# A change to a kernel

A Trainium2 kernel in raw Bass. Each change is traced through the code before it is run; then its result is given, and at the end why.

## The inputs

From the reference program:

~~~python
D_MODEL = 1024
BATCH = 1
SEQ = 256
DEPTH = 1
HG_HEADS = 8
HG_KEY_DIM = 128
HG_VAL_DIM = D_MODEL // HG_HEADS
HG_KEY = HG_HEADS * HG_KEY_DIM
HG_VAL = HG_HEADS * HG_VAL_DIM
HG_CHUNK = 64
SG_GROUPS = 8
SG_GROUP_DIM = 64
SG_WIDTH = SG_GROUPS * SG_GROUP_DIM
SG_CHUNK = 128
FFN_HIDDEN = ((8 * D_MODEL // 3 + 255) // 256) * 256
PLE_DIM = 256
EPS = 1e-6
IN_SPLITS = (HG_KEY, HG_KEY, HG_KEY, HG_VAL, HG_VAL, SG_WIDTH, SG_WIDTH, D_MODEL, D_MODEL)
N_IN = HG_KEY * 3 + HG_VAL * 2 + SG_WIDTH * 2 + D_MODEL * 2
HEAD_DIM_A = 64
N_HEADS_A = 8
WIDTH_A = N_HEADS_A * HEAD_DIM_A
DILATED_BRANCHES = ((128, 1), (512, 4), (2048, 16))
N_HEADS_B = 8
QK_NOPE_DIM = 64
QK_ROPE_DIM = 32
V_HEAD_DIM = 64
QK_HEAD_DIM_B = QK_NOPE_DIM + QK_ROPE_DIM
Q_LORA_RANK = 768
KV_LORA_RANK = 256
WIDTH_B = N_HEADS_B * V_HEAD_DIM
ROPE_THETA = 10000.0
MIX_WIDTH = WIDTH_A + WIDTH_B
D_FF = 4 * D_MODEL
REL_BUCKETS = 32
REL_MAX_DIST = 2048
Q_BLOCK = 128
IN_WIDTH = sum(IN_SPLITS_2)
def setup_inputs(seed=0):
    out = dict(first_inputs(seed))
    for name, value in second_inputs(seed + 1).items():
        if name != "x":
            out[name + "_2"] = value
    return out
def setup_inputs(seed=0):
    import zlib
    import numpy as np
    out = dict(_drawn_inputs(seed))
    spreads = {}
    factors = {'sg_ln_b': 5.306,
     'norm_mix_g_2': 5.322,
     'qnorm_a_g_2': 8.0,
     'knorm_a_g_2': 8.0,
     'cq_norm_g_2': 8.0,
     'ckv_norm_g_2': 8.0,
     'qnorm_b_g_2': 8.0,
     'knorm_b_g_2': 8.0,
     'norm_ffn_g_2': 5.669}
    for name, (base, spread) in spreads.items():
        noise = np.random.default_rng([zlib.crc32(name.encode()), seed]).standard_normal(out[name].shape)
        drawn = base * np.exp(spread * noise) if base else spread * noise
        out[name] = __import__('jax').numpy.asarray(drawn.astype(out[name].dtype))
    for name, factor in factors.items():
        out[name] = (out[name] * factor).astype(out[name].dtype)
    return out
~~~

## The kernel

This version passes the check below. Parts that the changes do not touch are left out, as marked.

~~~python
from contextlib import ExitStack
import numpy as np
import concourse.bass as bass
from concourse import mybir
F32 = mybir.dt.float32
F32R = mybir.dt.float32r
I32 = mybir.dt.int32
ALU = mybir.AluOpType
ACT = mybir.ActivationFunctionType
AX = mybir.AxisListType.X
P = 128
T = 256
D = 1024
DT = D // P
UNIT = 2048
RING = 3
SLOTS = 4
HEADS = 8
FFN = 2816
FFN2 = 4096
EPS = 1e-6
# ... lines 22 to 28 left out
PAIRS1 = FFN // 256
U_PG = U_F1 + 3 * PAIRS1
U_CQ = U_PG + 4
U_CKV, U_QA, U_KR, U_KA = U_CQ + 3, U_CQ + 4, U_CQ + 6, U_CQ + 7
U_VA, U_UK, U_UQ = U_CQ + 9, U_CQ + 11, U_CQ + 12
# ... lines 34 to 62 left out
def banks_of(u):
    if u in (U_WB, U_WB + 1, U_PLE) or U_UK <= u:
        return ()
    if U_F1 <= u < U_PG:
# ... lines 67 to 71 left out
    before, count = [], [0] * RING
    for u in range(UNITS):
        before.append(tuple(count))
        for b in banks_of(u):
            count[b] += 1
    return before
# ... lines 78 to 93 stand in the diff
    return (u - U_Q[0]) // 6 * 4 + (u - U_Q[0]) % 6 - 2
def before(kind, stage):
    stages = list(SIGNALS[kind])
    return sum(SIGNALS[kind][s] for s in stages[:stages.index(stage)])
def hgrn_schedule():
    steps = {}
    for g, first in enumerate((10, 18)):
        for lv in range(9):
            steps.setdefault(first + lv, []).append(("level", g, lv))
# ... lines 103 to 108 left out
def build_blocks(nc, w, xT, pT, par, cst, lvl, sgw, sgb, lnr, rel, oneh, maskb, pos, out):
    scratch = nc.dram_tensor("bias_scratch", [HEADS, 512], F32, kind="Internal").ap()
    ctx = ExitStack()
    with ctx:
# ... lines 113 to 115 left out
        def sem(name):
            if name not in sems:
                sems[name] = ctx.enter_context(nc.semaphore(name))
            return sems[name]
        whi = sb("whi", [P, SLOTS, UNIT], F32R)
        with nc.sbuf_tensor("raw", [P, SLOTS, UNIT], F32) as raw:
            pass
        wlo = sb("wlo", [P, SLOTS, UNIT], F32R)
        xh = sb("xh", [P, 20, T], F32R)
        xl = sb("xl", [P, 20, T], F32R)
# ... lines 126 to 131 left out
        rx = sb("rx", [P, 2, P])
        bcs = sb("bcs", [P, T])
        nt = sb("nt", [P, 4, 32])
        eps_s = sb("eps_s", [P, 4])
        rtok = sb("rtok", [P, len(NORMS), 4])
        gqk = sb("gqk", [P, 1])
        half_s = sb("half_s", [P, 4])
        nti = sb("nti", [P, 32], I32)
        rs = sb("rs", [P, 32])
        ps = [ctx.enter_context(nc.psum_tensor(f"ps{b}", [P, 512], F32)) for b in range(8)]
        def view(at, tiles, inner=T):
            return work[:, at * T:(at + tiles) * T].rearrange("p (n t) -> p n t", t=inner)
        def col(name, k=0, a=0, b=P):
            return par_s[a:b, PAR[name] + k:PAR[name] + k + 1]
        def two(ap):
            return ap.rearrange("p (a t) -> p a t", a=2)
        def alternating(pair, level, first, start=0, tokens=4 * T):
# ... lines 149 to 152 left out
        ident = cst_s[:, C_ID:C_ID + P]
# ... lines 154 to 158 left out
        sgw_s, sgb_s = view(64, 4, P), view(68, 2, P)
        vn = view(28, 4, 512)
        bout = view(84, 4)
        G = []
        for g in range(2):
            a = 28 * g
            G.append(dict(q=view(a, 4), Q=(view(a + 4, 4), view(a + 8, 4)),
                          K=(view(a + 12, 4), view(a + 16, 4)), F=(view(a + 20, 4), view(a + 24, 4)),
                          ksum=view(56 + 8 * g, 4), Kc=view(68 - 8 * g, 4),
                          S=work[:, (56 + 8 * g) * T:(64 + 8 * g) * T].rearrange("p (s h t) -> p s h t", s=2, t=T)))
        zi = view(72, 8, D)
        t1 = view(80, 4, 512)
        ga, zg, gb = view(4, 8), view(12, 8), view(20, 8)
        sqo = [view(56, 4), view(52, 4)]
        rxo = view(32, 8, P)
# ... lines 174 to 179 stand in the diff
        silu = work[:, 72 * T:74 * T]
        hid = [view(74, 2), view(76, 2), view(78, 2)]
        gated = work[:, 32 * T:34 * T]
        sgate = view(74, 4, 512)
        gtmp = work[:, 78 * T:80 * T]
        bias = view(0, 8)
        qa, ka = view(8, 4), view(12, 4)
        sqA, kxA = view(16, 8), view(16, 4, 512)
        va, vb = view(24, 4, 512), view(28, 4, 512)
        bcs2, rxc = view(56, 2), view(58, 2, P)
        c8, sqc, yc = view(32, 8), view(48, 8), view(64, 8)
        qb, kb, qsw, sqq, sqk = view(48, 8), view(56, 8), view(64, 8), view(72, 8), view(32, 8)
        kxB = view(32, 6, 96)
        ms, rh = (nt[:, 2 * i:2 * i + 2, :].rearrange("p a n -> p (a n)") for i in range(2))
# ... lines 194 to 206 left out
        def _(sp):
# ... lines 208 to 213 left out
            for u in range(1, UNITS):
                if u >= SLOTS:
                    sp.wait_ge(sem("unit_used"), u + 1 - SLOTS)
                sp.dma_start(raw[:, u % SLOTS, :], w[stored(u)]).then_inc(sem(f"raw_in{u % SLOTS}"), 16)
# ... lines 218 to 222 left out
        def _(pool):
# ... lines 224 to 229 left out
            nc.gpsimd.memset(half_s[:, :], -0.5).then_inc(sem("half"), 1)
            pool.wait_ge(sem("half"), 1)
            def token_factors(n):
                pool.wait_ge(sem("eps_added"), n + 1)
                w = 4 if NORMS[n] == "c" else 2
                nc.gpsimd.tensor_tensor(rtok[:, n, 0:w], eps_s[:, 0:w], half_s[:, 0:w], ALU.pow).then_inc(sem("rtok"), 1)
            token_factors(0)
            pool.wait_ge(sem("norm_stats"), before("st", "o") + 1)
            pool.dma_start(pT_s, pT).then_inc(sem("p_in"), 16)
            def residual(name, k):
                t = slice(2 * k, 2 * k + 2)
                pool.wait_ge(sem(name + "_y"), k + 1)
                nc.gpsimd.tensor_tensor(x[:, t, :], x[:, t, :], tmp2[:, t, :], ALU.add).then_inc(sem(name + "_xp"), 1)
            token_factors(1)
# ... lines 244 to 255 stand in the diff
            pool.wait_ge(sem("bvec"), 1)
            pool.dma_start(scratch, bvec[0:HEADS, 0, :]).then_inc(sem("scr_out"), 16)
# ... lines 258 to 265 stand in the diff
                nc.gpsimd.tensor_tensor(rh[:, a:a + n], ms[:, a:a + n], half_s[:, 0:1].broadcast_to([P, n]), ALU.pow)\
                    .then_inc(sem(name + "_fac"), 1)
                pool.wait_ge(sem(name + "_fac"), 1)
            def rotate(j):
                pool.wait_ge(sem("uq_ev"), j + 1)
                q_, w_ = qb[64:96, 2 * j:2 * j + 2, :], qsw[64:96, 2 * j:2 * j + 2, :]
# ... lines 272 to 274 left out
                nc.gpsimd.tensor_tensor(q_, q_, w_, ALU.add).then_inc(sem("q_rot"), 1)
                pool.wait_ge(sem("q_rot"), j + 1)
            head_factors("sa", 0, 32)
            pool.wait_ge(sem("rope"), 1)
            head_factors("sk", 32, 16)
            for j in range(4):
                rotate(j)
# ... lines 282 to 288 stand in the diff
            def split_hi(u):
                slot = u % SLOTS
                act.wait_ge(sem(f"raw_in{slot}"), 16 * (u // SLOTS + (slot > 0)))
                A(whi[:, slot, :], raw[:, slot, :], ACT.Copy).then_inc(sem("hi_ready"), 1)
            def ahead(u):
                if u + RING < UNITS:
                    split_hi(u + RING)
            def filled(u):
                act.wait_ge(sem("unit_used"), u + 1)
            def evac(u, outs, func, b=None, **kw):
                b = u % RING if b is None else b
                src = two(ps[b][:, :]) if len(outs.shape) == 3 else ps[b][:, :]
                return A(outs, src, func, **kw).then_inc(sem(f"evac{b}"), 1)
# ... lines 302 to 307 left out
            def gained_hi(name, gain, dst, k):
                for t in (2 * k, 2 * k + 1):
                    ins = A(xh[:, dst + t, :], x[:, t, :], ACT.Copy, scale=col(gain, t))
                ins.then_inc(sem("act_hi"), 1)
            def activated(u, dst, func, source=None, last=True, **kw):
                act.wait_ge(sem(f"evac{u % RING}"), FILLS[u][u % RING] + 1)
                ins = A(dst, dst if source is None else source, func, **kw)
                if last:
                    ins.then_inc(sem("z_act"), 1)
            def bc_copy(name):
                act.wait_ge(sem("norm_bc"), before("bc", name) + 1)
                A(bcs[:, :], ps[7][:, T:2 * T], ACT.Copy).then_inc(sem("norm_bcs"), 1)
# ... lines 320 to 323 left out
            for half in range(2):
                cols = slice(half * UNIT // 2, (half + 1) * UNIT // 2)
                act.wait_ge(sem(f"raw_half{half}"), 16)
                A(whi[:, 0, cols], raw[:, 0, cols], ACT.Copy).then_inc(sem(("first_hi", "hi_ready")[half]), 1)
# ... lines 328 to 331 left out
            for k in range(2):
                A(sq1[:, 4 * k:4 * k + 4, :], x[:, 4 * k:4 * k + 4, :], ACT.Square).then_inc(sem("norm_sq"), 1)
# ... lines 334 to 339 left out
            act.wait_ge(sem("rtok"), 1)
# ... lines 341 to 348 left out
            def both_ways(g, lv):
# ... lines 350 to 354 left out
                A(kc, alternating(G[g]["K"], lv, 0), ACT.Copy).then_inc(sem("Kc"), 1)
            def hgrn_act(kind, g, lv):
                H = G[g]
                if kind == "level" and (g, lv) == (1, 1):
                    both_ways(g, lv)
                if kind == "level" and lv in (0, 8):
                    act.wait_ge(sem(f"lv_mm{g}"), lv + 1)
                    for s in range(2):
                        cols = (s if lv == 0 else 1 - s) * P
                        A(H["S"][:, s, :, cols:cols + P], ps[3 + 2 * g + s][:, :].rearrange("p (h t) -> p h t", h=4),
                          ACT.Copy).then_inc(sem(f"lv_copy{g}"), 1)
                if kind == "pv":
                    act.wait_ge(sem(f"pv_mm{g}"), 1)
                    for s in range(2):
                        src = ps[3 + 2 * g + s][:, :].rearrange("p (h t) -> p h t", h=2)
                        A(H["q"][:, 2 * s:2 * s + 2, :], src, ACT.Copy)
                        A(sqo[g][:, 2 * s:2 * s + 2, :], src, ACT.Square).then_inc(sem(f"o_sq{g}"), 1)
            for u in range(4, 32):
# ... lines 373 to 376 left out
                if u < U_ZI:
                    g, r = divmod(u - 4, 6)
                    part, m = divmod(r, 2)
                    H = G[g]
                    if part == 0:
                        activated(u, H["q"][:, 2 * m:2 * m + 2, :], ACT.Silu)
                    else:
# ... lines 384 to 386 left out
                        A(K_, K_, ACT.Sigmoid, scale=-1.0).then_inc(sem("z_k"), 1)
                        act.wait_ge(sem("lb"), 1)
                        act.wait_ge(sem("z_k"), k_index(u) + 1)
                        for h in (2 * m, 2 * m + 1):
# ... lines 391 to 393 left out
                            ins = A(H["K"][part - 1][:, h, :], H["K"][part - 1][:, h, :], ACT.Copy, scale=lb[:, 2, c:c + 1])
                        ins.then_inc(sem("gates"), 1)
# ... lines 396 to 407 left out
                if u == 7:
                    act.wait_ge(sem("b_out"), 1)
                    A(xh[:, 16:20, :], bout, ACT.Copy).then_inc(sem("b_hi"), 1)
                if u == U_GB + 1:
                    split_x("a", afull, 8, 2, 1)
            def merged_hi(m):
                act.wait_ge(sem("act_y"), before("y", "m") + m + 1)
                A(xh[:, 2 * m:2 * m + 2, :], merged[:, 2 * m:2 * m + 2, :], ACT.Copy).then_inc(sem("act_hi"), 1)
# ... lines 416 to 422 left out
            for m in range(4):
                u = U_WOUT + m
                filled(u)
                A(sq2[:, 2 * m:2 * m + 2, :], two(ps[u % RING][:, :]), ACT.Square).then_inc(sem("mix_sq"), 1)
                for t in range(2):
                    ins = A(mix[:, 2 * m + t, :], ps[u % RING][:, t * T:(t + 1) * T], ACT.Copy, scale=col("mix_post", 2 * m + t))
                ins.then_inc(sem(f"evac{u % RING}"), 1)
                ahead(u)
                if m == 1:
                    act.wait_ge(sem("p_in"), 16)
                    A(xh[:, 16:18, :], pT_s, ACT.Copy).then_inc(sem("p_hi"), 1)
            for k in range(4):
# ... lines 435 to 439 left out
                A(sq3[:, 2 * k:2 * k + 2, :], x[:, 2 * k:2 * k + 2, :], ACT.Square).then_inc(sem("norm_sq"), 1)
            ahead(U_PLE)
            filled(U_PLE)
            for b in range(4):
                A(plx[:, 2 * b:2 * b + 2, :], two(ps[3 + b][:, :]), ACT.Copy).then_inc(sem("ple_copy"), 1)
# ... lines 445 to 447 left out
            def hidden_hi(j, hidden_name, tile, slot_h):
                act.wait_ge(sem(hidden_name + "_y"), j + 1)
                A(xh[:, tile:tile + 2, :], hid[slot_h], ACT.Copy).then_inc(sem(hidden_name + "_hi"), 1)
            split_hi(U_F1 + RING)
            split_hi(U_F1 + 1 + RING)
            bc_copy("n3")
            silu_pair(0)
            hidden_hi(0, "hid", 0, 0)
            for j in range(1, PAIRS1):
# ... lines 457 to 459 left out
                split_hi(u + 1 + RING)
                hidden_hi(j, "hid", 2 * (j % 2), j % 2)
                split_hi(u + 2 + RING)
            for b in range(4):
                if b < 3:
# ... lines 465 to 480 stand in the diff
                filled(u)
                evac(u, sgate[:, m % 2, :], ACT.Sigmoid)
                if m < 3:
                    ahead(u)
                act.wait_ge(sem("pg_x"), m + 1)
                gained_hi("n5", "mix2", 8, m)
                A(sq3[:, 2 * m:2 * m + 2, :], x[:, 2 * m:2 * m + 2, :], ACT.Square).then_inc(sem("norm_sq"), 1)
            ahead(U_PG + 3)
            def evacuated(u):
                act.wait_ge(sem(f"evac{u % RING}"), FILLS[u][u % RING] + 1)
            def latents_sq(m):
                evacuated(U_CQ + m)
                A(sqc[:, 2 * m:2 * m + 2, :], c8[:, 2 * m:2 * m + 2, :], ACT.Square).then_inc(sem("c_sq"), 1)
# ... lines 494 to 497 left out
            def latents_hi(i):
                k = LATENTS[i]
                act.wait_ge(sem("act_y"), before("y", "c") + i + 1)
                A(xh[:, 2 * k:2 * k + 2, :], yc[:, 2 * k:2 * k + 2, :], ACT.Copy).then_inc(sem("act_hi"), 1)
# ... lines 502 to 508 left out
            act.wait_ge(sem("norm_bc"), before("bc", "c") + 1)
            A(bcs2[:, :, :], two(ps[7][:, :]), ACT.Copy).then_inc(sem("norm_bcs"), 1)
# ... lines 511 to 524 left out
            act.wait_ge(sem(f"evac{U_KR % RING}"), FILLS[U_KR][U_KR % RING] + 1)
            act.wait_ge(sem("act_lo"), before("lo", "c") + 4)
            A(sqk[64:96, :, :], kr[64:96, 0:1, :].broadcast_to([32, HEADS, T]), ACT.Square).then_inc(sem("kr_sq"), 1)
# ... lines 528 to 537 left out
            def softmax_exp(p):
                act.wait_ge(sem("head_max"), p + 1)
                for hh in range(2):
                    for s in range(2):
                        sl = slice(0, P) if s == 0 else slice(P, 384)
                        k = 2 * hh + s
                        A(probs[:, 2 * (p % 2) + hh, sl], probs[:, 2 * (p % 2) + hh, sl], ACT.Exp,
                          bias=smx[:, p % 2, 1, k:k + 1], accum_out=smx[:, p % 2, 2, k:k + 1]).then_inc(sem("head_exp"), 1)
            def probs_copy(p):
                act.wait_ge(sem("head_tr"), p + 1)
                for hh in range(2):
                    A(probsT[:, 2 * (p % 2) + hh, :], ps[5 + hh][:, 0:384], ACT.Copy).then_inc(sem("head_trc"), 1)
            def heads_hi(p):
                act.wait_ge(sem("head_pv"), p + 1)
                A(xh[:, 8 + p, :], ps[7][:, 0:T], ACT.Copy).then_inc(sem("head_mh"), 1)
            def keys_evac(j):
# ... lines 554 to 558 left out
                hs = slice(2 * j, 2 * j + 2)
                A(sqk[0:64, hs, :], src, ACT.Square)
                A(kb[0:64, hs, :], src, ACT.Copy, scale=col("kb", 0, 0, 64)).then_inc(sem("uk_ev"), 1)
            def queries_evac(j):
# ... lines 563 to 565 left out
                    filled(U_UQ + 2)
                b = j % RING
                src = ps[b][0:96, :].rearrange("p (h t) -> p h t", h=2)
                hs = slice(2 * j, 2 * j + 2)
                A(qsw[64:96, hs, :], ps[b][96:128, :].rearrange("p (h t) -> p h t", h=2), ACT.Copy)
                A(sqq[0:96, hs, :], src, ACT.Square)
# ... lines 572 to 578 stand in the diff
                keys_evac(j)
            ahead(U_VA + 1)
            probs_copy(0)
            softmax_exp(1)
            ahead(U_UK)
            heads_hi(0)
# ... lines 585 to 603 left out
            for m in range(4):
                act.wait_ge(sem("wo_x"), 4 + m + 1)
                gained_hi("n6", "ffn2", 0, m)
                A(sq3[:, 2 * m:2 * m + 2, :], x[:, 2 * m:2 * m + 2, :], ACT.Square).then_inc(sem("norm_sq"), 1)
            ahead(U_WO + 3)
            def relu_pair(j, u, bank):
                act.wait_ge(sem("unit_used"), u + 1)
# ... lines 611 to 624 left out
        def _(dve):
            V = nc.vector
            chained = [0]
            def count(ins):
                chained[0] += 1
                ins.then_inc(sem("dve_chain"), 1)
            def link(ins):
                count(ins)
                dve.wait_ge(sem("dve_chain"), chained[0])
            def split_lo(u):
                slot = u % SLOTS
# ... lines 636 to 641 left out
            def evacuated(u):
                b = u % RING
                dve.wait_ge(sem(f"evac{b}"), FILLS[u][b] + 1)
# ... lines 645 to 654 left out
            def norm_factors(name, n, w=2):
                dve.wait_ge(sem("norm_stats"), before("st", name) + 1)
                V.tensor_scalar(eps_s[:, 0:w], ps[7][:, 0:w], EPS, None, ALU.add).then_inc(sem("eps_added"), 1)
                dve.wait_ge(sem("rtok"), n + 1)
                V.tensor_copy((rx if w == 2 else rxc)[:, :, :], rtok[:, n, 0:w].unsqueeze(2).broadcast_to([P, w, P])).then_inc(sem("norm_factors"), 1)
            def fold(sq):
                for n in (4, 2, 1):
                    ins = V.tensor_tensor(sq[:, 0:n, :], sq[:, 0:n, :], sq[:, n:2 * n, :], ALU.add)
                    if n > 1:
                        link(ins)
                ins.then_inc(sem("folded"), 1)
            def fold_pair(sq, k):
                if k:
                    link(V.tensor_tensor(sq[:, 0:2, :], sq[:, 0:2, :], sq[:, 2 * k:2 * k + 2, :], ALU.add))
                if k == 3:
                    V.tensor_tensor(sq[:, 0, :], sq[:, 0, :], sq[:, 1, :], ALU.add).then_inc(sem("folded"), 1)
            def gained_lo(name, gain, dst, k):
                dve.wait_ge(sem("act_hi"), before("hi", name) + k + 1)
                for t in (2 * k, 2 * k + 1):
                    ins = V.scalar_tensor_tensor(xl[:, dst + t, :], x[:, t, :], col(gain, t), xh[:, dst + t, :].bitcast(F32),
                                                 ALU.mult, ALU.subtract)
                ins.then_inc(sem("act_lo"), 1)
            def factors_by_tile(n):
                return bcs[:, :].unsqueeze(1).broadcast_to([P, n, T])
            def scaled(u, dst):
                dve.wait_ge(sem("unit_used"), u + 1)
                V.tensor_tensor(dst, two(ps[u % RING][:, :]), factors_by_tile(2), ALU.mult).then_inc(sem(f"evac{u % RING}"), 1)
# ... lines 682 to 702 left out
            dve.wait_ge(sem("norm_sq"), 2)
# ... lines 704 to 740 left out
            def tree_update(g, lv):
                H = G[g]
# ... lines 743 to 756 left out
            def hgrn_dve(kind, g, lv):
                H = G[g]
# ... lines 759 to 777 left out
            for u in range(2, 32):
# ... lines 779 to 815 left out
                    dve.wait_ge(sem("norm_stats"), before("st", "o") + 1)
                    rsqrt(ps[7][:, 0:16], rs[:, 0:16], 16)
                    V.tensor_copy(rxo, rs[:, 0:16].unsqueeze(2).broadcast_to([P, 16, P])).then_inc(sem("norm_factors"), 1)
                if u == U_GB + 1:
                    for h in range(HEADS):
                        if h % 2 == 0:
                            dve.wait_ge(sem("norm_bc"), before("bc", "o") + h // 2 + 1)
# ... lines 823 to 829 left out
                if u == 7:
                    dve.wait_ge(sem("b_hi"), 1)
                    V.tensor_tensor(xl[:, 16:20, :], bout, xh[:, 16:20, :].bitcast(F32), ALU.subtract).then_inc(sem("b_lo"), 1)
            def merged_lo(k):
                dve.wait_ge(sem("act_hi"), before("hi", "m") + k + 1)
                V.tensor_tensor(xl[:, 2 * k:2 * k + 2, :], merged[:, 2 * k:2 * k + 2, :],
                                xh[:, 2 * k:2 * k + 2, :].bitcast(F32), ALU.subtract).then_inc(sem("act_lo"), 1)
            activated(U_GB + 3)
            for n in range(2):
                u = U_WB + n
                dve.wait_ge(sem("unit_used"), u + 1)
                for b in range(2):
                    t = slice(4 * n + 2 * b, 4 * n + 2 * b + 2)
                    V.tensor_tensor(mtmp[:, t, :], gb[:, t, :], two(ps[3 + 2 * n + b][:, :]), ALU.mult).then_inc(sem("gated_b"), 1)
                ahead(u)
            dve.wait_ge(sem("gated_b"), 4)
            for m in range(4):
# ... lines 847 to 850 left out
                dve.wait_ge(sem("unit_used"), u + 1)
                V.tensor_tensor(ga[:, t, :], ga[:, t, :], two(ps[u % RING][:, :]), ALU.mult).then_inc(sem(f"evac{u % RING}"), 1)
                evacuated(u)
                V.tensor_tensor(merged[:, t, :], mtmp[:, t, :], ga[:, t, :], ALU.add).then_inc(sem("act_y"), 1)
# ... lines 855 to 860 left out
            for m in range(4):
                dve.wait_ge(sem("mix_sq"), m + 1)
                fold_pair(sq2, m)
                if m == 2:
                    dve.wait_ge(sem("p_hi"), 1)
                    V.tensor_tensor(xl[:, 16:18, :], pT_s, xh[:, 16:18, :].bitcast(F32), ALU.subtract).then_inc(sem("p_lo"), 1)
# ... lines 867 to 871 left out
            dve.wait_ge(sem("norm_bc"), before("bc", "n2") + 1)
            fac = ps[7][:, T:2 * T].unsqueeze(1).broadcast_to([P, 2, T])
            for k in range(4):
                t = slice(2 * k, 2 * k + 2)
                V.tensor_tensor(tmp2[:, t, :], mix[:, t, :], fac, ALU.mult).then_inc(sem("n2_y"), 1)
                if k == 0:
                    dve.wait_ge(sem("n2_y"), 1)
                    V.tensor_tensor(x[:, t, :], x[:, t, :], tmp2[:, t, :], ALU.add).then_inc(sem("n2_x"), 1)
# ... lines 880 to 884 left out
            for k in range(4):
                dve.wait_ge(sem("norm_sq"), before("sq", "n3") + k + 1)
                fold_pair(sq3, k)
            ahead(U_PLE)
            def gate_scaled(j, u, bank):
                dve.wait_ge(sem("unit_used"), u + 1)
                if not isinstance(j, int) or j >= 1:
                    dve.wait_ge(sem("gated"), j)
                V.tensor_tensor(two(silu), two(ps[bank][:, :]), factors_by_tile(2), ALU.mult).then_inc(sem("gate_r"), 1)
            def hidden(j, slot_h, u_up, bank):
# ... lines 895 to 897 left out
                V.tensor_tensor(two(gated), two(silu), factors_by_tile(2), ALU.mult).then_inc(sem("gated"), 1)
                dve.wait_ge(sem("unit_used"), u_up + 1)
# ... lines 900 to 902 left out
                V.tensor_tensor(hid[slot_h], two(gated), two(ps[bank][:, :]), ALU.mult).then_inc(sem("hid_y"), 1)
# ... lines 904 to 910 left out
            dve.wait_ge(sem("norm_bcs"), before("bcs", "n3") + 1)
# ... lines 912 to 915 left out
            for j in range(1, PAIRS1):
                u = U_F1 + 3 * j - 1
                gate_scaled(j, u, u % RING)
                split_lo(u + RING)
                split_lo(u + 1 + RING)
                hidden(j, j % 2, u + 1, (u + 1) % RING)
                hidden_lo(j, j % 2, "hid", 0)
                split_lo(u + 2 + RING)
            def x_lo(k):
# ... lines 925 to 950 stand in the diff
                    gained_lo("n5", "mix2", 8, m - 1)
                evacuated(u)
                if m:
                    dve.wait_ge(sem("pg_x"), m)
                link(V.tensor_tensor(two(gtmp),
                                     two(sgate[:, m % 2, :]), plx[:, 2 * m:2 * m + 2, :], ALU.mult))
                V.tensor_tensor(x[:, 2 * m:2 * m + 2, :], x[:, 2 * m:2 * m + 2, :],
                                two(gtmp), ALU.add).then_inc(sem("pg_x"), 1)
# ... lines 959 to 963 left out
            gained_lo("n5", "mix2", 8, 3)
            dve.wait_ge(sem("bv_mm"), 1)
            V.tensor_copy(bvec[0:HEADS, 0, :], ps[3][0:HEADS, :]).then_inc(sem("bvec"), 1)
            for k in range(4):
                dve.wait_ge(sem("norm_sq"), before("sq", "n5") + k + 1)
# ... lines 969 to 975 stand in the diff
                if width:
                    V.tensor_scalar(ms[:, a:a + n], src, float(width), float(width * EPS), ALU.mult, ALU.add).then_inc(sem(name + "_eps"), 1)
                else:
                    V.tensor_scalar(ms[:, a:a + n], src, EPS, None, ALU.add).then_inc(sem(name + "_eps"), 1)
            def logits_row(p):
# ... lines 981 to 983 left out
                if p >= 4:
                    dve.wait_ge(sem(f"sq{p - 4}_fac"), 1)
# ... lines 986 to 1009 left out
            def heads_lo(p):
                dve.wait_ge(sem("head_mh"), p + 1)
                V.tensor_tensor(xl[:, 8 + p, :], ps[7][:, 0:T], xh[:, 8 + p, :].bitcast(F32), ALU.subtract)\
# ... lines 1013 to 1017 left out
            dve.wait_ge(sem("norm_bcs"), before("bcs", "n5") + 1)
            for m in range(4):
                scaled(U_CQ + m, c8[:, 2 * m:2 * m + 2, :])
                dve.wait_ge(sem("c_sq"), m + 1)
                if m in (1, 2):
                    link(V.tensor_tensor(sqc[:, 0:2, :], sqc[:, 0:2, :], sqc[:, 2 * m:2 * m + 2, :], ALU.add))
                if m >= 2:
# ... lines 1025 to 1031 stand in the diff
                k = LATENTS[i]
                for t in (2 * k, 2 * k + 1):
                    gain = col("cq", t) if t < 6 else col("ckv", t - 6)
                    ins = V.scalar_tensor_tensor(yc[:, t, :], c8[:, t, :], gain, bcs2[:, t // 6, :], ALU.mult, ALU.mult)
                    if t % 2:
                        ins.then_inc(sem("act_y"), 1)
                    else:
                        count(ins)
            def latents_lo(i):
                k = LATENTS[i]
                dve.wait_ge(sem("act_hi"), before("hi", "c") + i + 1)
                V.tensor_tensor(xl[:, 2 * k:2 * k + 2, :], yc[:, 2 * k:2 * k + 2, :], xh[:, 2 * k:2 * k + 2, :].bitcast(F32),
# ... lines 1044 to 1056 left out
            V.tensor_tensor(k_, ps[U_KR % RING][64:96, 0:T], bcs[64:96, :], ALU.mult).then_inc(sem(f"evac{U_KR % RING}"), 1)
# ... lines 1058 to 1060 left out
            V.tensor_tensor(gqk[:, :], col("qa"), col("ka"), ALU.mult).then_inc(sem("red"), 1)
# ... lines 1062 to 1085 left out
            V.tensor_scalar(sink[64:96, 0, :], sink[64:96, 0, :], col("kb_swap", 0, 64, 96), sgn, ALU.mult, ALU.mult).then_inc(sem("rope"), 1)
# ... lines 1087 to 1096 left out
            V.tensor_scalar(ms2[:, :, 8:16], st2[:, :, 8:16], EPS, None, ALU.add).then_inc(sem("sa_eps"), 1)
# ... lines 1098 to 1102 left out
            for b in range(2):
                dve.wait_ge(sem("sa_bc"), b + 1)
                V.scalar_tensor_tensor(ka[:, 2 * b:2 * b + 2, :], ka[:, 2 * b:2 * b + 2, :], gqk[:, 0:1],
                                       two(ps[3 + b][:, :]), ALU.mult, ALU.mult).then_inc(sem("ka_n"), 1)
# ... lines 1107 to 1151 left out
            dve.wait_ge(sem("unit_used"), U_WO + 1)
# ... lines 1153 to 1160 left out
            dve.wait_ge(sem("unit_used"), U_WO + 2)
# ... lines 1162 to 1174 left out
            for m, bank in enumerate((2, 1, 0, 3)):
                if m % 2 == 0:
                    dve.wait_ge(sem("wo_bank"), m // 2 + 1)
                else:
                    dve.wait_ge(sem("unit_used"), U_WO + 3 + m // 2)
# ... lines 1180 to 1184 left out
            def relu_square(j, slot_h, slot):
# ... lines 1186 to 1188 left out
                V.tensor_tensor(hid[slot_h], two(silu),
                                two(ps[slot][:, :]), ALU.mult).then_inc(sem("hid2_y"), 1)
# ... lines 1191 to 1193 left out
            dve.wait_ge(sem("norm_sq"), before("sq", "n6") + 4)
            fold(sq3)
            for j in range(1, PAIRS2):
                u0 = U_F2 + 2 * j - 1
                ahead(u0)
                relu_square(j, j % 3, u0 % RING)
# ... lines 1200 to 1206 stand in the diff
            for b in range(4):
                if b < 3:
                    dve.wait_ge(sem("out_bank"), b + 1)
                else:
                    dve.wait_ge(sem("unit_used"), UNITS)
                link(V.tensor_tensor(tmp2[:, 2 * b:2 * b + 2, :], two(ps[3 + b][:, :]), factors_by_tile(2), ALU.mult))
                V.tensor_tensor(x[:, 2 * b:2 * b + 2, :], x[:, 2 * b:2 * b + 2, :], tmp2[:, 2 * b:2 * b + 2, :],
                                ALU.add).then_inc(sem("out_ready"), 1)
        @block.tensor
        def _(pe):
            mm = nc.tensor.matmul
            def mm3(out, slot, at, tile, start, stop, width=P, skip=False):
                hi = whi[:, slot, at:at + width]
                mm(out, hi, xh[:, tile, :], start=start, stop=False, skip_group_check=skip)
                mm(out, hi, xl[:, tile, :], start=False, stop=False, skip_group_check=skip)
# ... lines 1222 to 1224 left out
            def bank_free(u, b):
                if FILLS[u][b]:
                    pe.wait_ge(sem(f"evac{b}"), FILLS[u][b])
            def used(ins):
                ins.then_inc(sem("unit_used"), 1)
# ... lines 1230 to 1252 left out
            def token_major(u0, base, x_name=None, between=None, inside=None):
                for n in range(2):
# ... lines 1255 to 1259 left out
                    for s in range(2):
                        o = ps[(u0 + s) % RING][:, :]
                        for k in range(4):
# ... lines 1263 to 1265 left out
                            xs = slice(s * P, (s + 1) * P)
                            wc = slice(512 * k, 512 * k + 512)
                            first, end = n == 0 and k == 0, n == 1 and k == 3
# ... lines 1269 to 1276 left out
            def idle_products(bank, n):
                for _ in range(n):
                    mm(ps[bank][:, P:2 * P], ident, ident, start=True, stop=True)
            def norm_stats(name, sq):
                pe.wait_ge(sem("folded"), list(FOLDED).index(name) + 1)
                for s in range(2):
                    last = mm(ps[7][:, s:s + 1], sq[:, 0, s * P:(s + 1) * P], mean_col(MEAN_D), start=True, stop=True)
                last.then_inc(sem("norm_stats"), 1)
            def norm_bc(name):
                pe.wait_ge(sem("norm_factors"), before("rx", name) + 1)
                for s in range(2):
                    last = mm(ps[7][:, T + s * P:T + (s + 1) * P], rx[:, s, :], ident, start=True, stop=True)
                last.then_inc(sem("norm_bc"), 1)
            def first_products(half):
                pairs = [(s, 2 * half + k) for s in range(2) for k in range(2)]
                o = [ps[(U_ZV + s) % RING][:, :] for s in range(2)]
                xs = [slice(s * P, (s + 1) * P) for s in range(2)]
# ... lines 1294 to 1307 left out
            for s in range(2):
                o = ps[(U_ZV + s) % RING][:, :]
                for k in range(4):
                    if s == 0 and k % 2 == 0:
                        pe.wait_ge(sem("act_lo"), before("lo", "n1") + 3 + k // 2)
                    xs = slice(s * P, (s + 1) * P)
                    wc = slice(512 * k, 512 * k + 512)
# ... lines 1315 to 1332 left out
            def hgrn_pe(kind, g, lv):
                H = G[g]
# ... lines 1335 to 1361 left out
                if kind == "pv":
                    pe.wait_ge(sem(f"lv_copy{g}"), 4)
                    for h in range(4):
                        for s in range(2):
                            hh = 4 * g + h
                            if h == 0 and s == 0:
                                for uu in (U_ZI + 1, U_ZI + 3):
                                    for v in (uu - 1, uu):
                                        pe.wait_ge(sem(f"evac{v % RING}"), FILLS[v][v % RING] + 1)
# ... lines 1371 to 1373 left out
            for u in range(U_ZU, U_WB):
# ... lines 1375 to 1387 left out
                if u == U_GB:
# ... lines 1389 to 1394 left out
                    last.then_inc(sem("norm_stats"), 1)
                if u == U_GB + 1:
                    pe.wait_ge(sem("norm_factors"), before("rx", "o") + 1)
                    for h in range(HEADS):
                        for s in range(2):
                            last = mm(ps[3 + h // 2][:, (h % 2) * T + s * P:(h % 2) * T + (s + 1) * P], rxo[:, 2 * h + s, :],
                                      ident, start=True, stop=True)
                        if h % 2:
                            last.then_inc(sem("norm_bc"), 1)
# ... lines 1404 to 1430 left out
            def last_down(slot, base, signal):
                for b in range(4):
                    for m in (2 * b, 2 * b + 1):
                        for kk in range(2):
                            last = mm3(ps[3 + b][:, (m % 2) * T:(m % 2 + 1) * T], slot, (8 * kk + m) * P, base + kk,
                                       False, kk == 1, skip=True)
                    if b < 3:
                        last.then_inc(sem(signal), 1)
                    else:
                        used(last)
            def down(slot, base, first):
                for kk in range(2):
                    for m in range(DT):
                        start = first and kk == 0 and m % 2 == 0
# ... lines 1445 to 1450 stand in the diff
                        between()
                    for k in range(8):
                        last = mm3(ps[u % RING][:, m * T:(m + 1) * T], u % SLOTS, (8 * m + k) * P, base + k, k == 0, k == 7)
                return last
            first_unit(U_F1, 8, "n3")
            two_tiles(U_F1 + 1, 8)
            norm_stats("n3", sq3)
            def ffn1_step(j, u):
                first = j == 1
                pe.wait_ge(sem("lo_ready"), u + 1)
                if not first:
                    pe.wait_ge(sem("gate_r"), j)
                used(pair_tiles(u, 8, between=(lambda: norm_bc("n3")) if first else None))
                pe.wait_ge(sem("lo_ready"), u + 2)
                if first:
                    pe.wait_ge(sem("gate_r"), 1)
                else:
                    pe.wait_ge(sem("hid_y"), j)
                used(pair_tiles(u + 1, 8))
                pe.wait_ge(sem("lo_ready"), u + 3)
# ... lines 1471 to 1487 stand in the diff
                else:
                    two_tiles(U_PG + m, 0)
                if m == 2:
                    pe.wait_ge(sem("rel_in"), 16)
                    pe.wait_ge(sem("oneh_in"), 16)
                    mm(ps[3][0:HEADS, :], rel_s[0:33, 0, 0:HEADS], oneh_s[0:33, 0, :], start=True, stop=True)\
                        .then_inc(sem("bv_mm"), 1)
            def latent_stats():
                pe.wait_ge(sem("c_folded"), 2)
                pe.wait_ge(sem("norm_bcs"), before("bcs", "n5") + 1)
                for which, t, c in ((MEAN_CQ, 0, 0), (MEAN_CKV, 6, 2)):
                    for s in range(2):
                        last = mm(ps[7][:, c + s:c + s + 1], sqc[:, t, s * P:(s + 1) * P], mean_col(which), start=True, stop=True)
                last.then_inc(sem("norm_stats"), 1)
            def latent_bc():
                pe.wait_ge(sem("norm_factors"), before("rx", "c") + 1)
                for c in range(4):
                    last = mm(ps[7][:, c * P:(c + 1) * P], rxc[:, c, :], ident, start=True, stop=True)
                last.then_inc(sem("norm_bc"), 1)
# ... lines 1507 to 1515 left out
            def dilated_bc():
                pe.wait_ge(sem("sa_kx"), 1)
                for j in range(4):
                    for s in range(2):
                        last = mm(ps[3 + j // 2][:, (j % 2) * T + s * P:(j % 2) * T + (s + 1) * P], kxA[:, s, j * P:(j + 1) * P],
                                  ident, start=True, stop=True)
# ... lines 1522 to 1524 left out
            two_tiles(U_CQ + 1, 8, between=lambda: norm_stats("n5", sq3))
            two_tiles(U_CQ + 2, 8, between=lambda: norm_bc("n5"))
# ... lines 1527 to 1537 left out
            for s in range(2):
                b = (u + 1 + s) % RING
                bank_free(u, b)
                for k in range(2):
                    xs = slice(s * P, (s + 1) * P)
                    wc = slice(1024 + 512 * k, 1536 + 512 * k)
# ... lines 1544 to 1580 left out
            def pv(p):
# ... lines 1582 to 1587 left out
                elif 2 <= p < 6:
                    pe.wait_ge(sem(f"sq{p - 2}_eps"), 1)
# ... lines 1590 to 1745 left out
def _weights(a):
    f = lambda n: np.asarray(a[n], np.float32) if a[n].ndim == 2 else np.asarray(a[n][0], np.float32)
    w = f("w_in")
    q, ff, fb, zi, zg, zu, zv, ga, gb = np.split(w, np.cumsum([1024] * 5 + [512] * 2 + [1024]), axis=1)
# ... lines 1750 to 1754 left out
    gate, up, down = f("w_gate"), f("w_up"), f("w_down")
# ... lines 1756 to 1762 left out
    qa, ka, va, cq, ckv, kr = np.split(w2, np.cumsum([512, 512, 512, 768, 256]), axis=1)
# ... lines 1764 to 1840 left out
~~~

## The check

Each version is built for the chip and then run in the instruction-level simulator with its race detector on. The run must end, and the outputs must be finite and agree with the reference within bounds. A version can fail by a data race, a semaphore race, a deadlock, NaN or inf, wrong values, a read of memory that it has not written, or a refusal by the build. The simulator fills memory that was never written with NaN and refuses most reads of bytes that still belong to an earlier tile.

## Change 1, to the kernel above

~~~diff
--- before.py
+++ after.py
@@ -78,16 +78,17 @@
 FILLS = fill_counts()
 SIGNALS = {
     "sq": dict(n1=2, n3=4, n4=4, n5=4, n6=4),
-    "st": dict(n1=1, o=1, n2=1, n3=1, n4=1, n5=1, c=1, n6=1),
-    "rx": dict(n1=1, o=1, n2=1, n3=1, n4=1, n5=1, c=1, n6=1),
-    "bc": dict(n1=1, o=4, n2=1, n3=1, n4=1, n5=1, c=1, n6=1),
+    "st": dict(n1=1, o=1, n2=1, n3=1, n5=1, c=1, n6=1),
+    "rx": dict(n1=1, o=1, n2=1, n3=1, n5=1, c=1, n6=1),
+    "bc": dict(n1=1, o=4, n2=1, n3=1, n5=1, c=1, n6=1),
     "bcs": dict(n1=1, n3=1, n5=1, c=1, n6=1),
     "y": dict(a=2, m=4, c=4),
     "hi": dict(n1=4, a=2, m=4, n3=4, ff=4, n5=4, c=4, n6=4),
     "lo": dict(n1=4, a=2, m=4, n3=4, ff=4, n5=4, c=4, n6=4),
 }
-FOLDED = ("n1", "n2", "n3", "n4", "n5", "n6")
-NORMS = ("n1", "n2", "n3", "n4", "n5", "c", "n6")
+FOLDED = ("n1", "n2", "n3", "n5", "n6")
+NORMS = ("n1", "n2", "n3", "n5", "c", "n6")
+TURNED = (3, 4, 7, 0)
 def z_index(u):
     return u - U_ZU if u < U_ZI else u - U_ZU - 4
 def k_index(u):
@@ -174,6 +175,8 @@
         afull = view(40, 8)
         merged, mtmp = view(48, 8), view(56, 8)
         mix, sq2, tmp2 = view(0, 8), view(8, 8), view(16, 8)
+        ytok, ysq, diag = view(0, 8, D), view(8, 8, 512), view(16, 1, P)
+        ffsum, ffvar, fffac = nt[:, 0, 0:4], nt[:, 1, 0:2], nt[:, 2, 0:2]
         sq3 = view(24, 8)
         plx = view(56, 8)
         pT_s = view(80, 2)
@@ -244,12 +247,11 @@
             for k in range(1, 4):
                 residual("n2", k)
             token_factors(2)
-            token_factors(3)
-            for k in range(1, 4):
-                residual("ff", k)
+            for t in range(2):
+                pool.wait_ge(sem("ff_eps"), t + 1)
+                nc.gpsimd.tensor_tensor(fffac[:, t:t + 1], ffvar[:, t:t + 1], half_s[:, 0:1], ALU.pow).then_inc(sem("ff_fac"), 1)
             pool.wait_ge(sem("p_lo"), 1)
-            pool.wait_ge(sem("ff_x"), 1)
-            pool.wait_ge(sem("ff_xp"), 3)
+            pool.wait_ge(sem("ff_x"), 8)
             pool.dma_start(oneh_s[0:33, 0, :], oneh).then_inc(sem("oneh_in"), 16)
             pool.wait_ge(sem("rel_one"), 1)
             pool.dma_start(rel_s[0:32, 0, 0:HEADS], rel).then_inc(sem("rel_in"), 16)
@@ -258,8 +260,8 @@
             pool.wait_ge(sem("scr_out"), 16)
             pool.dma_start(bias[:, :, :], bass.AP(scratch.tensor, 0, [[1, P], [512, HEADS], [1, T]])).then_inc(sem("bias_in"), 16)
             pool.dma_start(ang[64:96, 0, :].bitcast(I32), pos[0:1, :].broadcast_to([32, T])).then_inc(sem("pos_in"), 16)
+            token_factors(3)
             token_factors(4)
-            token_factors(5)
             pool.dma_start(maskb_s[:, 0, :], maskb).then_inc(sem("maskb_in"), 16)
             def head_factors(name, a, n):
                 pool.wait_ge(sem(name + "_eps"), 1)
@@ -282,7 +284,7 @@
                 head_factors(f"sq{j}", 48 + 4 * j, 4)
             for s in ("bias_in", "pos_in", "maskb_in"):
                 pool.wait_ge(sem(s), 16)
-            token_factors(6)
+            token_factors(5)
         @block.scalar
         def _(act):
             A = nc.scalar.activation
@@ -465,16 +467,10 @@
                     act.wait_ge(sem("ff_bank"), b + 1)
                 else:
                     filled(U_PG - 1)
-                A(sq2[:, 2 * b:2 * b + 2, :], two(ps[3 + b][:, :]), ACT.Square).then_inc(sem("norm_sq"), 1)
-                for t in range(2):
-                    ins = A(mix[:, 2 * b + t, :], ps[3 + b][:, t * T:(t + 1) * T], ACT.Copy, scale=col("ffn_post", 2 * b + t))
-                ins.then_inc(sem("ff_copy"), 1)
+                A(ysq[:, b, :], ps[3 + b][:, :], ACT.Square, accum_out=ffsum[:, b:b + 1]).then_inc(sem("norm_sq"), 1)
             ahead(U_PG - 1)
             for k in range(4):
-                if k == 0:
-                    act.wait_ge(sem("ff_x"), 1)
-                else:
-                    act.wait_ge(sem("ff_xp"), k)
+                act.wait_ge(sem("ff_x"), 2 * k + 2)
                 A(xh[:, 2 * k:2 * k + 2, :], x[:, 2 * k:2 * k + 2, :], ACT.Copy).then_inc(sem("act_hi"), 1)
             for m in range(4):
                 u = U_PG + m
@@ -572,7 +568,7 @@
                 A(qb[0:96, hs, :], src, ACT.Copy, scale=col("qb", 0, 0, 96)).then_inc(sem("uq_ev"), 1)
             filled(U_VA + 1)
             for s in range(2):
-                evac(U_VA + s, va[:, s, :], ACT.Copy, scale=rtok[:, 4, s:s + 1])
+                evac(U_VA + s, va[:, s, :], ACT.Copy, scale=rtok[:, 3, s:s + 1])
             keys_evac(0)
             softmax_exp(0)
             for j in range(1, 4):
@@ -925,26 +921,41 @@
                 dve.wait_ge(sem("act_hi"), before("hi", "ff") + k + 1)
                 V.tensor_tensor(xl[:, 2 * k:2 * k + 2, :], x[:, 2 * k:2 * k + 2, :], xh[:, 2 * k:2 * k + 2, :].bitcast(F32),
                                 ALU.subtract).then_inc(sem("act_lo"), 1)
+            def token_copy(b):
+                if b < 3:
+                    dve.wait_ge(sem("ff_bank"), b + 1)
+                else:
+                    dve.wait_ge(sem("unit_used"), U_PG)
+                V.tensor_copy(ytok[:, b // 2, (b % 2) * 512:(b % 2 + 1) * 512], ps[3 + b][:, :]).then_inc(sem("ff_copy"), 1)
+            def token_mean(t):
+                dve.wait_ge(sem("norm_sq"), before("sq", "n4") + 2 * t + 2)
+                link(V.tensor_tensor(ffvar[:, t:t + 1], ffsum[:, 2 * t:2 * t + 1], ffsum[:, 2 * t + 1:2 * t + 2], ALU.add))
+                V.tensor_scalar(ffvar[:, t:t + 1], ffvar[:, t:t + 1], 1.0 / D, EPS, ALU.mult, ALU.add).then_inc(sem("ff_eps"), 1)
+            def token_diag(t):
+                dve.wait_ge(sem("ff_fac"), t + 1)
+                V.tensor_scalar(diag[:, t, :], ident, fffac[:, t:t + 1], None, ALU.mult).then_inc(sem("ff_diag"), 1)
+            def token_residual(m):
+                if m % 2 == 0:
+                    dve.wait_ge(sem("ff_turned"), m // 2 + 1)
+                V.scalar_tensor_tensor(x[:, m, :], ps[TURNED[m // 2]][:, (m % 2) * T:(m % 2 + 1) * T], col("ffn_post", m),
+                                       x[:, m, :], ALU.mult, ALU.add).then_inc(sem("ff_x"), 1)
+            token_copy(0)
+            token_copy(1)
+            token_mean(0)
+            token_copy(2)
+            token_diag(0)
+            token_copy(3)
+            token_mean(1)
+            token_diag(1)
             for k in range(4):
-                dve.wait_ge(sem("norm_sq"), before("sq", "n4") + k + 1)
-                fold_pair(sq2, k)
-            norm_factors("n4", 3)
-            dve.wait_ge(sem("norm_bc"), before("bc", "n4") + 1)
-            for k in range(4):
-                t = slice(2 * k, 2 * k + 2)
-                dve.wait_ge(sem("ff_copy"), k + 1)
-                V.tensor_tensor(tmp2[:, t, :], mix[:, t, :], fac, ALU.mult).then_inc(sem("ff_y"), 1)
-                if k == 0:
-                    dve.wait_ge(sem("ff_y"), 1)
-                    V.tensor_tensor(x[:, t, :], x[:, t, :], tmp2[:, t, :], ALU.add).then_inc(sem("ff_x"), 1)
-                if k >= 2:
-                    x_lo(k - 2)
-            x_lo(2)
+                token_residual(2 * k)
+                token_residual(2 * k + 1)
+                if k:
+                    x_lo(k - 1)
             x_lo(3)
             ahead(U_PG - 1)
             dve.wait_ge(sem("ple_copy"), 4)
-            dve.wait_ge(sem("ff_x"), 1)
-            dve.wait_ge(sem("ff_xp"), 3)
+            dve.wait_ge(sem("ff_x"), 8)
             for m in range(4):
                 u = U_PG + m
                 if m:
@@ -969,7 +980,7 @@
                 fold_pair(sq3, k)
             ahead(U_PG + 3)
             ahead(U_CQ)
-            norm_factors("n5", 4)
+            norm_factors("n5", 3)
             ahead(U_CQ + 1)
             redn = [0]
             def factor_input(name, src, a, n, width):
@@ -1025,7 +1036,7 @@
                     t = 0 if m == 2 else 6
                     V.tensor_tensor(sqc[:, t, :], sqc[:, t, :], sqc[:, t + 1, :], ALU.add).then_inc(sem("c_folded"), 1)
                     ahead(U_CQ + m)
-            norm_factors("c", 5, 4)
+            norm_factors("c", 4, 4)
             def scaled_heads(m):
                 scaled((U_QA, U_QA + 1, U_KA, U_KA + 1)[m], (qa if m < 2 else ka)[:, 2 * (m % 2):2 * (m % 2) + 2, :])
             def latents(i):
@@ -1200,7 +1211,7 @@
                 hidden_lo(j, j % 3, "hid2", 8)
                 ahead(u0 + 1)
                 if j == PAIRS2 - 3:
-                    norm_factors("n6", 6)
+                    norm_factors("n6", 5)
             dve.wait_ge(sem("norm_bcs"), before("bcs", "n6") + 1)
             link(V.tensor_tensor(bcs[:, :], bcs[:, :], bcs[:, :], ALU.mult))
             dve.wait_ge(sem("wo_x"), 8)
@@ -1445,6 +1456,13 @@
                         last = mm3(ps[3 + m // 2][:, (m % 2) * T:(m % 2 + 1) * T], slot, (8 * kk + m) * P, base + kk,
                                    start, False, skip=True)
                 return last
+            def token_down(slot, base, s, c, kk, first, end):
+                xs = slice(s * P, (s + 1) * P)
+                wc = slice(1024 * kk + 512 * c, 1024 * kk + 512 * c + 512)
+                o = ps[3 + 2 * s + c][:, :]
+                mm(o, xh[:, base + kk, xs], whi[:, slot, wc], start=first, stop=False, skip_group_check=True)
+                mm(o, xl[:, base + kk, xs], whi[:, slot, wc], start=False, stop=False, skip_group_check=True)
+                return mm(o, xh[:, base + kk, xs], wlo[:, slot, wc], start=False, stop=end, skip_group_check=True)
             def pair_tiles(u, base, between=None):
                 for m in range(2):
                     if between and m:
@@ -1471,17 +1489,38 @@
                 pe.wait_ge(sem("hid_lo"), j)
                 if first:
                     pe.wait_ge(sem("ple_copy"), 4)
-                used(down((u + 2) % SLOTS, 2 * ((j - 1) % 2), first))
+                for kk in range(2):
+                    for s in range(2):
+                        for c in range(2):
+                            last = token_down((u + 2) % SLOTS, 2 * ((j - 1) % 2), s, c, kk, first and kk == 0, False)
+                used(last)
             for j in range(1, PAIRS1):
                 ffn1_step(j, U_F1 + 3 * j - 1)
             arrived(U_PG - 1)
             pe.wait_ge(sem("hid_lo"), PAIRS1)
-            last_down((U_PG - 1) % SLOTS, 2 * ((PAIRS1 - 1) % 2), "ff_bank")
-            idle_products(0, 14)
-            norm_stats("n4", sq2)
-            idle_products(0, 5)
-            norm_bc("n4")
-            idle_products(0, 9)
+            for s in range(2):
+                for c in range(2):
+                    for kk in range(2):
+                        last = token_down((U_PG - 1) % SLOTS, 2 * ((PAIRS1 - 1) % 2), s, c, kk, False, kk == 1)
+                    if 2 * s + c < 3:
+                        last.then_inc(sem("ff_bank"), 1)
+                    else:
+                        used(last)
+            def turned(s, m):
+                return mm(ps[TURNED[m // 2]][:, (m % 2) * T + s * P:(m % 2) * T + (s + 1) * P], ytok[:, s, m * P:(m + 1) * P],
+                          diag[:, s, :], start=True, stop=True)
+            pe.wait_ge(sem("ff_copy"), 2)
+            pe.wait_ge(sem("ff_diag"), 1)
+            for m in range(8):
+                turned(0, m)
+            idle_products(2, 5)
+            pe.wait_ge(sem("ff_copy"), 4)
+            pe.wait_ge(sem("ff_diag"), 2)
+            for m in range(8):
+                last = turned(1, m)
+                if m % 2:
+                    last.then_inc(sem("ff_turned"), 1)
+            idle_products(2, 6)
             for m in range(4):
                 if m == 0:
                     first_unit(U_PG, 0, "ff")
~~~

### Trace

1. Hunks in order.
 - SIGNALS loses n4 from st, rx and bc; FOLDED and NORMS lose n4; TURNED=(3,4,7,0) is new.
 - New views: `ytok` (tiles 0–7, [P,2,1024]), `ysq` (8–15, [P,4,512]), `diag` (16, [P,2,128]); `ffsum`, `ffvar`, `fffac` in `nt`.
 - Pool: two pow steps on `ff_eps`/`ff_fac`; the `ff` residuals go; `ff_x` reaches 8; token_factors are renumbered.
 - ACT: one Square per bank 3–6 with `accum_out`; hi split on `ff_x`; `rtok` index 4 becomes 3.
 - DVE: token_copy, token_mean, token_diag, token_residual; norm_factors indices change.
 - PE: token_down into banks 3–6, then `turned` into banks 3, 4, 7, 0; idle products move to bank 2.

2. Do the counts still agree? NORMS is n1 0, n2 1, n3 2, n5 3, c 4, n6 5. DVE calls norm_factors with 3, 4 and 5, and Pool calls token_factors(3), (4), (5). `eps_added` waits of n+1 match the order n1, n2, n3, n5, c, n6. FOLDED puts n5 at index 3, so PE waits `folded` ≥ 4, and n1, n2, n3, n5 supply four. "sq" keeps n4=4, and ACT still increments `norm_sq` four times there. Other uses of `rtok` in left-out lines cannot be seen.

3. Is the token-major product right? Formerly output tile m of hidden tile kk was at column (8kk+m)·128. Now `wc` is 1024kk+512c, 512 wide, which covers the same columns for m=4c..4c+3. `xh[:, base+kk, xs]` is stationary [128 hidden, 128 tokens], so the output is [128 tokens, 512], one full bank, 3+2s+c. The three hi/lo terms match mm3.

4. Accumulation flags: at j=1, start holds only for kk=0, once in each of four banks; j=2..10 and the last pair add. Each bank has one group, so no first matmul clears another group's bits. `ple_copy` ≥ 4 still protects banks 3–6 before the first write.

5. Arithmetic of the norm: `ffsum[:, 2t]+ffsum[:, 2t+1]` sums 1024 squares per token; 1/D and EPS follow, then the power -0.5. `turned` gives ytokᵀ·diag, that is [feature, token] scaled per token; the residual multiplies by `ffn_post` and adds x. This equals the removed computation.

6. Same-engine read after write in token_mean: the first add is wrapped in `link`, which waits `dve_chain`, before the in-place tensor_scalar. DVE waits `ff_fac` before reading `fffac`, and Pool waits `ff_eps` before reading `ffvar`. These are ordered.

7. Are banks 3 and 4 free when `turned(0, m)` overwrites them? `ff_copy` ≥ 2 covers DVE's copies of banks 3 and 4. `ff_diag` ≥ 1 follows `ff_fac` 1, `ff_eps` 1 and `norm_sq` +2, which is ACT's Square of both banks. The writers are ordered after both readers. Bank 7's earlier n3 reader finished before `gate_r`; bank 0's FFN readers finished before `hid_lo` = PAIRS1.

8. Does U_PG write bank 0 while DVE still reads turned tiles 6 and 7? The numbering lines are left out. Visible counts suggest 32 and 33 for U_WB, then four units gated by `ga`, four U_WOUT, U_PLE 42, U_F1 43 and U_PG 76, so bank 1. Bank 0 then comes with U_PG+2, and x_lo(3), on which U_PG's last tiles should depend, follows residual 7. No conflict shows, though the first_unit body is not printed.

9. Residual and x: `ff_turned` rises to 4 after odd m of s=1, and DVE waits m//2+1 at even m. ACT waits `ff_x` ≥ 2k+2 before tiles 2k and 2k+1; x_lo(k) waits `act_hi`, so it follows. DVE issues residuals 2 and 3 before x_lo(0), which needs only `ff_x` 2. There is no cycle.

10. Reuse of work: tiles 0–16 held mix, sq2 and tmp2, used for n2, and the old ff step wrote there too. Pool's later DMAs wait `ff_x` ≥ 8, which follows PE's reads of `ytok` and `diag` and ACT's writes of `ysq`. That covers bias and any table placed there.

11. What orders the two readers of each accumulated bank? ACT waits `ff_bank` ≥ b+1 and runs `A(ysq[:, b, :], ps[3 + b][:, :], ACT.Square, ...)`. DVE waits the same `ff_bank` ≥ b+1 and runs `V.tensor_copy(ytok[...], ps[3 + b][:, :])`. For b=0 both are released by the same increment onto bank 3, all four quadrants. For b=1 both go to bank 4 on `ff_bank` 2.

12. For b=2, DVE has first passed token_mean(0), so ACT may be ahead: DVE waited only for `norm_sq` +2, while ACT may be in its Square of bank 5. For b=3 both wait on the last down's `unit_used`; the Square of bank 6 and the copy meet again. No wait on `norm_sq` precedes token_copy(0), and none on `ff_copy` precedes the Square.

13. Does a pair of reads count? The Trainium skill's PSUM page states that a ScalarE read and a VectorE read of one bank and quadrant at once raise `PSUM_COLLISION`, and that colliding reads return wrong data; the hardware does not arbitrate. The removed code had ACT do both the Square and the scaled Copy of a bank, with no second reader. Elsewhere, heads_lo reads bank 7 only after `head_mh` from ACT's copy. The pairing here is new and unordered.

14. Operand legality: PSUM reads come from ACT and DVE only; Pool touches only `nt`. token_residual has one PSUM tensor input plus x in SBUF. Each matmul output stays in one bank. Nothing here calls for refusal.

15. Ranking: counts, values and buffer reuse hold on the printed lines. The one fault is the unordered ACT and DVE access to banks 3 to 6, met at b=0 as soon as `ff_bank` reaches 1. It would be reported as a bank conflict provided the detector counts two reads, which leaves real room for a pass. The forecast is a race on a PSUM bank.

Verdict before the run: it fails with a data race (chance of passing: 45 in 100).

### Result

The version failed with a data race.

~~~text
PsumBankConflict: PSUM bank conflict (core 0): Activation READ(ps3) and the earlier DVE READ(ps3) both use PSUM bank 3, partitions 0-31, and nothing orders them: the earlier instruction is DVE instruction #383 and engine Activation is only synchronized with DVE instructions through #381.
Prior Instruction I-2034 : DVE TensorCopy wait:S[ff_bank]>=1 out=[dt.float32@work_set:[[22528, 128], [1, 512]]] in=[dt.float32@ps3_set:[[512, 128], [1, 512]]]  update:S[ff_copy]++1
Current Instruction I-867 : ACT Activation wait:S[ff_bank]>=1 out=[dt.float32@work_set+2048:[[22528, 128], [1, 512]], dt.float32@nt_set:[[128, 128], [1, 1]]] in=[dt.float32@ps3_set:[[512, 128], [1, 512]], 0, 1, 0] func=ActivationFunctionType.Square  update:S[norm_sq]++1
~~~

## Trying a fix

Step 11 found this at b=0: DVE instruction #383 is token_copy(0), the current ACT instruction the Square, both on ps3 under `ff_bank` >= 1. Each copy needs its own Square's `norm_sq`; waiting in token_copy serializes all four banks, bank 6's `unit_used` branch included.

~~~diff
--- before.py
+++ after.py
@@ -927,4 +927,5 @@
                 else:
                     dve.wait_ge(sem("unit_used"), U_PG)
+                dve.wait_ge(sem("norm_sq"), before("sq", "n4") + b + 1)
                 V.tensor_copy(ytok[:, b // 2, (b % 2) * 512:(b % 2 + 1) * 512], ps[3 + b][:, :]).then_inc(sem("ff_copy"), 1)
             def token_mean(t):
~~~

The n1 and n3 Squares raise `norm_sq` to 6, so the copies wait for 7, 8, 9 and 10, each signalled by the Square of the same bank. Those Squares wait only for PE, so no cycle arises. `token_mean` already waits for 8 and 10. The remaining risk is a fault hidden behind this one, in the turned tiles in banks 7 and 0 or in the reuse of `work` and `nt`; the printed waits appear to order them. Chance of passing: 85 in 100.

The patched version passed the check.

The run confirms that the one added wait cures the fault: each DVE copy now follows the ACT Square of its own bank. By the printed waits the other order, each Square after the copy of its bank, would also do; it was not run. The patch gives up only the chance of a copy starting before that Square ends; the kept `ff_bank` and `unit_used` waits became redundant. The passing run reported no fault in banks 7 and 0, `work` or `nt`. The patched version was not run on a chip.

## Why change 1 failed

Two engines on one PSUM bank and quadrant must be ordered, even if both only read; the rule stands in the Trainium skill's PSUM page. Before the change ACT alone read banks 3 to 6 here, with the Square and the scaled Copy, so there was no second engine to order.

A run on a chip could raise the error and return wrong data too: the skill page measured both for ScalarE and VectorE reads on overlapping streams. How far these two reads overlap was not measured.

The trace in hindsight. The forecast of a race was right, though 45 in 100 left much room. Steps 11 and 13 decided it. Step 12 is false in "No wait on `norm_sq` precedes token_copy(0)": the n3 folds wait `norm_sq` up to `before("sq", "n3") + 4` = 6 beforehand. The true fact is that none covers the n4 increments, 7 to 10, so the finding stands. The result settles step 15's doubt whether the detector counts two reads: it does. Step 8 rested on left-out unit numbers and an unprinted `first_unit` body; the patched version keeps that code and passed. Step 14's "Pool touches only `nt`" is inexact: the new Pool step also reads `half_s`, which is in SBUF too, so its conclusion stands.

To carry over. When a change lets a second engine read or write a PSUM bank and quadrant, check that waits order the two accesses, directly or through a chain of other instructions; a shared wait on the producer alone does not order them.
